# A change to a kernel

A Trainium2 kernel in Tile. Each change is traced through the code before it is run; then its result is given, and at the end why.

## The inputs

From the reference program:

~~~python
D_MODEL = 1024
BATCH = 1
SEQ = 512
DEPTH = 2
CHUNK = 64
EPS = 1e-6
A_HEADS = 4
A_WIDTH = D_MODEL
A_HEAD_DIM = A_WIDTH // A_HEADS
CONV_WIDTH = 4
B_HEADS = 8
B_WIDTH = D_MODEL
B_HEAD_DIM = B_WIDTH // B_HEADS
SB_BLOCK = 128
POOL_WINDOWS = (2, 4, 8, 16)
C_GROUPS = len(POOL_WINDOWS)
C_WIDTH = 2 * D_MODEL
C_GROUP_DIM = C_WIDTH // C_GROUPS
N_EVEN = (DEPTH + 1) // 2
N_ODD = DEPTH // 2
EVEN_SPLITS = [A_WIDTH] * 5 + [A_HEADS] * 2 + [B_WIDTH] * 4
EVEN_IN = sum(EVEN_SPLITS)
EVEN_OUT = A_WIDTH + B_WIDTH
ODD_IN = 2 * C_WIDTH
kernel_name = "hybrid_mlstm_stickbreak_pool_trunk"
_drawn_inputs = setup_inputs
def setup_inputs(seed: int = 0) -> dict:
    key = jax.random.key(seed)
    ks = jax.random.split(key, 14)
    f32 = jnp.float32
    x = jax.random.normal(ks[0], (BATCH, SEQ, D_MODEL), f32)
    pre_norm_g = 1.0 + 0.02 * jax.random.normal(ks[1], (DEPTH, D_MODEL), f32)
    post_norm_g = 1.0 + 0.02 * jax.random.normal(ks[2], (DEPTH, D_MODEL), f32)
    w_in_ab = jax.random.normal(ks[3], (N_EVEN, D_MODEL, EVEN_IN), f32) * D_MODEL ** -0.5
    conv_qk = jax.random.normal(ks[4], (N_EVEN, CONV_WIDTH, 2 * A_WIDTH), f32) * CONV_WIDTH ** -0.5
    bias_i = 0.1 * jax.random.normal(ks[5], (N_EVEN, A_HEADS), f32)
    bias_f = 3.0 + 3.0 * jax.random.uniform(ks[6], (N_EVEN, A_HEADS), f32)
    head_norm_g = 1.0 + 0.02 * jax.random.normal(ks[7], (N_EVEN, A_WIDTH), f32)
    w_out_ab = jax.random.normal(ks[8], (N_EVEN, EVEN_OUT, D_MODEL), f32) * EVEN_OUT ** -0.5
    w_in_c = jax.random.normal(ks[9], (N_ODD, D_MODEL, ODD_IN), f32) * D_MODEL ** -0.5
    pool_w = jax.random.normal(ks[10], (N_ODD, C_GROUPS, C_GROUP_DIM, C_GROUP_DIM), f32) * C_GROUP_DIM ** -0.5
    pool_scale = 1.0 + 0.1 * jax.random.normal(ks[11], (N_ODD, C_WIDTH), f32)
    w_out_c = jax.random.normal(ks[12], (N_ODD, C_WIDTH, D_MODEL), f32) * C_WIDTH ** -0.5
    return {"x": x, "pre_norm_g": pre_norm_g, "post_norm_g": post_norm_g,
            "w_in_ab": w_in_ab, "conv_qk": conv_qk, "bias_i": bias_i, "bias_f": bias_f,
            "head_norm_g": head_norm_g, "w_out_ab": w_out_ab,
            "w_in_c": w_in_c, "pool_w": pool_w, "pool_scale": pool_scale, "w_out_c": w_out_c}
def setup_inputs(seed=0):
    import zlib
    import numpy as np
    out = dict(_drawn_inputs(seed))
    spreads = {}
    factors = {'post_norm_g': 2.75, 'bias_i': 8.0, 'head_norm_g': 4.288}
    for name, (base, spread) in spreads.items():
        noise = np.random.default_rng([zlib.crc32(name.encode()), seed]).standard_normal(out[name].shape)
        drawn = base * np.exp(spread * noise) if base else spread * noise
        out[name] = __import__('jax').numpy.asarray(drawn.astype(out[name].dtype))
    for name, factor in factors.items():
        out[name] = (out[name] * factor).astype(out[name].dtype)
    return out
~~~

## The kernel

This version passes the check below.

~~~python
import concourse.bass as bass
import concourse.tile as tile
from concourse import mybir
from concourse.masks import make_identity
F32 = mybir.dt.float32
F32R = mybir.dt.float32r
AF = mybir.ActivationFunctionType
ALU = mybir.AluOpType
PSUM = bass.MemoryType.PSUM
DRAM = bass.MemoryType.DRAM
NOSYNC = mybir.DependencyInfo(mybir.DependencyClass.NoSync, mybir.DependencyReason.DATA)
P = 128
S = 512
D = 1024
NB = S // P
NWARM = 12
WIDE = 4 * 264
EVEN = tuple(range(8, 16)) + tuple(range(8))
EVEN2 = EVEN[12:] + EVEN[:12]
ODD = tuple(range(16))
ODD2 = ODD[12:] + ODD[:12]
EPS = 1e-6
HA, HB = 4, 8
WINDOWS = (2, 4, 8, 16)
QA, KA, VA, OA, ZA, GI = 0, 1024, 2048, 3072, 4096, 5120
QB, KB, VB, ZB = 5128, 6152, 7176, 8200
ROW = (0, 512, 896, 1152)
EN = 1280
TABLE = {AF.Silu: "silu_and_others", AF.Sigmoid: "sigmoid_and_others",
         AF.Exp: "natural_log_exp_and_others", AF.Ln: "natural_log_exp_and_others",
         AF.Sqrt: "sqrt_and_others"}
def body(nc, tc, x, pre_g, post_g, w_in, conv, b_i, b_f, hn_g, w_out, w_in_c, pool_w,
         pool_scale, w_out_c, out):
    V, A, G, T = nc.vector, nc.scalar, nc.gpsimd, nc.tensor
    base = tc.tile_pool(name="base", bufs=1)
    psum = tc.tile_pool(name="psum", bufs=1, space=PSUM)
    dram = tc.tile_pool(name="dram", bufs=1, space=DRAM)
    with base as base, psum as psum, dram as dram:
        def bank(tag, bufs, name):
            return psum.tile([P, 512], F32, tag=tag, bufs=bufs, name=name)
        def pj(name): return bank("pj", 2, name)
        def sc(name): return bank("sc", 2, name)
        def ac(name): return bank("ac", 2, name)
        def xa(name): return bank("xa", 1, name)
        def xb(name): return bank("xb", 1, name)
        table = {"ins": None, "set": None}
        def link(i):
            if table["ins"] is not None:
                tc.add_manual_dep(i.ins, table["ins"].name, NOSYNC, reason="table order")
            table["ins"] = i.ins
        def act(dst, src, func, **kw):
            if table["set"] != TABLE[func]:
                table["set"] = TABLE[func]
                link(A.preload_act_table_set(TABLE[func]))
            link(A.activation(dst, src, func, **kw))
        def split(src, hi, lo):
            A.activation(hi, src, AF.Copy)
            V.tensor_tensor(lo, src, hi.bitcast(F32), op=ALU.subtract)
        def whl(name):
            return (base.tile([P, WIDE], F32R, tag="wh", bufs=4, name=f"wh_{name}"),
                    base.tile([P, WIDE], F32R, tag="wl", bufs=4, name=f"wl_{name}"))
        def load(parts, a, n, name):
            w32 = base.tile([P, 8 * WIDE // 4], F32, tag="w32", bufs=2, name=f"w32_{name}")
            w = w32[:, :a * n].rearrange("p (a n) -> p a n", a=a)
            for eng, dst, src in parts(w):
                eng.dma_start(dst, src.rearrange("(a p) n -> p a n", p=P))
            return w
        def halves(w, name, into=None):
            a, n = w.shape[1], w.shape[2]
            wh, wl = (t[:, :a * n].rearrange("p (a n) -> p a n", a=a) for t in (into or whl(name)))
            split(w, wh, wl)
            return wh, wl
        def mm3(dst, lhs, rhs, first, last, **kw):
            (ah, al), (bh, bl) = lhs, rhs
            T.matmul(dst, lhsT=ah, rhs=bh, start=first, stop=False, **kw)
            T.matmul(dst, lhsT=ah, rhs=bl, start=False, stop=False, **kw)
            T.matmul(dst, lhsT=al, rhs=bh, start=False, stop=last, **kw)
        hTh = base.tile([P, 8, S], F32R, name="hTh")
        hTl = base.tile([P, 8, S], F32R, name="hTl")
        y32 = base.tile([P, 16, S], F32, name="y32")
        yflat = y32.rearrange("p a n -> p (a n)")
        cT = base.tile([P, NB, HA], F32, name="cT")
        xt0 = [yflat[:, i * D:(i + 1) * D] for i in range(4)]
        xs0 = [yflat[:, (4 + i) * D:(5 + i) * D] for i in range(2)]
        gain0 = yflat[:, 6 * D:7 * D]
        xr = x[0].rearrange("(a p) d -> p a d", p=P)
        for n in range(2):
            nc.sync.dma_start(xt0[0][:, n * 512:n * 512 + 512], xr[:, 0, n * 512:n * 512 + 512])
        nc.sync.dma_start(gain0, pre_g[0].partition_broadcast(P))
        ident = base.tile([P, P], F32, name="ident")
        make_identity(nc, ident)
        warm = xa("warm")
        for i in range(NWARM):
            T.matmul(warm[:, :P], lhsT=ident, rhs=ident, start=True, stop=True)
        ones, neg, tri, mean256 = (base.tile([P, P], F32R, name=n)
                                   for n in ("ones", "neg", "tri", "mean256"))
        one = base.tile([P, P], F32, name="one")
        G.memset(one, 1.0)
        G.tensor_copy(ones, one)
        G.tensor_scalar(neg, one, -1.0, None, op0=ALU.mult)
        G.tensor_scalar(mean256, one, 1.0 / 256.0, None, op0=ALU.mult)
        G.affine_select(one, one, pattern=[[-1, P]], base=0, channel_multiplier=1,
                        compare_op=ALU.is_ge, fill=0.0)
        G.tensor_scalar(tri, one, -1.0, None, op0=ALU.mult)
        eps = base.tile([P, 1], F32, name="eps")
        G.memset(eps, EPS)
        invc = base.tile([P, 16], F32, name="invc")
        for t in range(16):
            G.memset(invc[:, t:t + 1], 1.0 / (t + 1))
        vrow = base.tile([88, P], F32, name="vrow")
        gb = base.tile([4, 2], F32, name="gb")
        vecs = base.tile([P, 88], F32, name="vecs")
        def vectors():
            A.dma_start(vrow[0:64], conv[0].rearrange("k (c p) -> (k c) p", p=P))
            A.dma_start(vrow[64:72], hn_g[0].rearrange("(c p) -> c p", p=P))
            A.dma_start(vrow[72:88], pool_scale[0].rearrange("(c p) -> c p", p=P))
            A.dma_start(gb[:, 0:1], b_i.rearrange("a b -> b a"))
            A.dma_start(gb[:, 1:2], b_f.rearrange("a b -> b a"))
            vps = xa("vps")
            T.transpose(vps[:, :88], vrow, ident[:88, :88])
            V.tensor_copy(vecs, vps[:, :88])
        def cw(k, c): return vecs[:, k * 16 + c:k * 16 + c + 1]
        def hg(c): return vecs[:, 64 + c:65 + c]
        def psc(c): return vecs[:, 72 + c:73 + c]
        def rstd(ss, name):
            q, o = (base.tile([P, 1], F32, tag="rs", bufs=6, name=f"{n}_{name}") for n in "qo")
            act(q, ss, AF.Sqrt, scale=1.0 / D, bias=eps)
            V.reciprocal(o, q)
            return o
        def prenorm(xt, xs, tt, gain, name, parts=1, keep=None):
            ss = base.tile([P, 1], F32, tag="ss", bufs=4, name=f"ss_{name}")
            if parts == 1:
                A.activation(xs, xt, AF.Square, accum_out=ss)
            else:
                s2 = base.tile([P, 2], F32, name=f"s2_{name}")
                for n in range(2):
                    cs = slice(n * 512, n * 512 + 512)
                    A.activation(xs[:, cs], xt[:, cs], AF.Square, accum_out=s2[:, n:n + 1])
                V.tensor_tensor(ss, s2[:, 0:1], s2[:, 1:2], op=ALU.add)
            r = rstd(ss, name)
            for half in range(2):
                hs = slice(half * 512, half * 512 + 512)
                V.scalar_tensor_tensor(xs[:, hs], xt[:, hs], r, gain[:, hs], op0=ALU.mult,
                                       op1=ALU.mult)
                tp = sc(f"tp{half}_{name}")
                for j in range(4):
                    k = half * 4 + j
                    T.transpose(tp[:, j * P:(j + 1) * P], xs[:, k * P:(k + 1) * P], ident)
                dst = (slice(None), slice(half * 4, half * 4 + 4), slice(tt * P, tt * P + P))
                tp = tp.rearrange("p (a n) -> p a n", a=4)
                split(tp, hTh[dst], hTl[dst])
                if keep is not None:
                    A.activation(keep[:, half * 4:half * 4 + 4], tp, AF.Copy)
        def col_load(src, name):
            w = load(lambda t: [(nc.sync, t, src)], 8, 256, name)
            return [lambda i=i: halves(w[:, :, i * P:i * P + P], f"{name}_{i}") for i in range(2)]
        def col_proj(w, ps, n0=0, n1=S):
            for k in range(8):
                mm3(ps[:, n0:n1], (w[0][:, k], w[1][:, k]),
                    (hTh[:, k, n0:n1], hTl[:, k, n0:n1]), k == 0, k == 7)
        def project2(src, name):
            for i, w in enumerate(col_load(src, name)):
                ps = pj(f"ps_{name}_{i}")
                col_proj(w(), ps)
                yield ps
        with tc.tile_pool(name="att", bufs=1) as at:
            def qkt(name): return at.tile([P, S], F32R, tag="qk", bufs=11, name=name)
            def tmp(name): return at.tile([P, S], F32, tag="tmp", bufs=7, name=name)
            def phi(name): return at.tile([P, S], F32R, tag="phi", bufs=4, name=name)
            def plo(name): return at.tile([P, S], F32R, tag="plo", bufs=4, name=name)
            def ozt(name): return at.tile([P, S], F32, tag="oz", bufs=7, name=name)
            def vtile(name):
                return (at.tile([P, NB, 256], F32R, tag="vh", bufs=2, name=f"vh_{name}"),
                        at.tile([P, NB, 256], F32R, tag="vl", bufs=2, name=f"vl_{name}"))
            v01 = [vtile(f"vb{h}") for h in range(2)]
            w01 = []
            def values01(tt):
                ps = pj(f"psv01_{tt}")
                ts = slice(tt * P, tt * P + P)
                for k in range(8):
                    wh, wl = w01[k // 2]
                    mm3(ps, (hTh[:, k, ts], hTl[:, k, ts]), (wh[:, k % 2], wl[:, k % 2]),
                        k == 0, k == 7)
                for h in range(2):
                    split(ps[:, 256 * h:256 * h + 256], v01[h][0][:, tt], v01[h][1][:, tt])
            for tt in range(NB):
                prenorm(xt0[tt], xs0[tt % 2], tt, gain0, f"p0{tt}", 1 if tt else 2)
                if tt == 0:
                    for i in range(2):
                        if i:
                            nc.sync.dma_start(xt0[1], xr[:, 1])
                        w = load(lambda t: [(nc.sync, t[:, 2 * j:2 * j + 2],
                                             w_in[0, 512 * i + 256 * j:512 * i + 256 * j + 256,
                                                  VB:VB + 512]) for j in range(2)], 4, 512, f"v01{i}")
                        w01.extend(halves(w[:, 2 * j:2 * j + 2], f"v01{i}{j}") for j in range(2))
                    for t in range(2, NB):
                        nc.sync.dma_start(xt0[t], xr[:, t])
                else:
                    values01(tt - 1)
            vectors()
            values01(NB - 1)
            gates = at.tile([P, NB, 8], F32, name="gates")
            rdr = dram.tile([4, EN + S], F32, name="rdr")
            def gate_rows():
                def row(off, n): return yflat[0:4, off:off + n]
                def blk(t): return t.rearrange("p (a n) -> p a n", a=NB)
                sb = [blk(row(768 * i, 768)) for i in range(2)]
                mb = [blk(row(1536 + 768 * i, 768)) for i in range(2)]
                f0, ig = row(3072, S), row(3584, S)
                d, m, t1 = blk(f0), blk(ig), mb[1][:, :, 64:]
                rows, en = row(1536, EN), row(0, S)
                ips, fps = sc("ips"), sc("fps")
                for tt in range(NB):
                    T.transpose(ips[0:4, tt * P:tt * P + P], gates[:, tt, 0:4], ident)
                    T.transpose(fps[0:4, tt * P:tt * P + P], gates[:, tt, 4:8], ident)
                V.tensor_scalar(ig, ips[0:4], gb[:, 0:1], None, op0=ALU.add)
                V.tensor_scalar(f0, fps[0:4], gb[:, 1:2], None, op0=ALU.add)
                A.activation(t1, blk(f0), AF.Abs)
                act(t1, t1, AF.Exp, scale=-1.0)
                act(t1, t1, AF.Ln, bias=1.0)
                for t in sb:
                    G.memset(t[:, :, 0:64], 0.0)
                for t in mb:
                    G.memset(t[:, :, 0:64], -1e30)
                V.scalar_tensor_tensor(sb[0][:, :, 64:], blk(f0), 0.0, t1, op0=ALU.min,
                                       op1=ALU.subtract)
                def scan(buf, op):
                    cur = 0
                    for sh in (1, 2, 4, 8, 16, 32, 64):
                        V.tensor_tensor(buf[1 - cur][:, :, 64:], buf[cur][:, :, 64:],
                                        buf[cur][:, :, 64 - sh:192 - sh], op=op)
                        cur = 1 - cur
                    return buf[cur][:, :, 64:]
                b = scan(sb, ALU.add)
                V.tensor_tensor(mb[0][:, :, 64:], blk(ig), b, op=ALU.subtract)
                cr = blk(ig)
                for B in range(NB):
                    V.tensor_scalar(cr[:, B], mb[0][:, B, 64:], b[:, B, 127:128], None, op0=ALU.add)
                cps = sc("cps")
                for B in range(NB):
                    T.transpose(cps[:, 4 * B:4 * B + 4], cr[:, B], ident[:4, :4])
                V.tensor_copy(cT, cps[:, :16].rearrange("p (a n) -> p a n", a=NB))
                mx = scan(mb, ALU.max)
                for B in range(NB):
                    V.scalar_tensor_tensor(m[:, B], mx[:, B], 0.0 if B == 0 else m[:, B - 1, 127:128],
                                           b[:, B], op0=ALU.max, op1=ALU.add)
                V.tensor_tensor(d, b, m, op=ALU.subtract)
                tot = base.tile([4, 1], F32, name="tot")
                V.tensor_tensor(tot, b[:, 1, 127:128], b[:, 2, 127:128], op=ALU.add)
                for s in range(NB):
                    for B in range(s, NB):
                        o = rows[:, ROW[s] + (B - s) * P:ROW[s] + (B - s + 1) * P]
                        if B == s:
                            V.tensor_scalar(o, d[:, B], b[:, B, 127:128], None, op0=ALU.subtract)
                        elif B == s + 1:
                            V.tensor_copy(o, d[:, B])
                        else:
                            t = tot if B == s + 3 else b[:, s + 1, 127:128]
                            V.tensor_scalar(o, d[:, B], t, None, op0=ALU.add)
                nc.sync.dma_start(rdr[:, :EN], rows)
                def floor():
                    act(blk(en), m, AF.Exp, scale=-1.0)
                    nc.sync.dma_start(rdr[:, EN:], en)
                return floor
            def conv_silu(ps, c, name):
                acc, u = ozt(f"cv_{name}"), ozt(f"u_{name}")
                A.activation(u, ps, AF.Copy)
                A.activation(acc, ps, AF.Copy, scale=cw(3, c))
                for j in range(1, 4):
                    V.scalar_tensor_tensor(acc[:, j:], u[:, :S - j], cw(3 - j, c), acc[:, j:],
                                           op0=ALU.mult, op1=ALU.add)
                act(acc, acc, AF.Silu)
                h, l = qkt(f"h_{name}"), qkt(f"l_{name}")
                V.tensor_copy(h, acc)
                V.tensor_tensor(l, acc, h.bitcast(F32), op=ALU.subtract)
                return h, l
            def values(col, name, with_gates=False):
                vh, vl = vtile(name)
                n = 264 if with_gates else 256
                def parts(t):
                    yield nc.sync, t[:, :, :256], w_in[0, :, col:col + 256]
                    if with_gates:
                        yield A, t[:, :, 256:], w_in[0, :, GI:GI + 8]
                w8 = load(parts, 8, n, name)
                w = [halves(w8[:, 4 * j:4 * j + 4], f"{name}{j}") for j in range(2)]
                for tt in range(NB):
                    ps = pj(f"psv_{name}{tt}")
                    for k in range(8):
                        wh, wl = w[k // 4]
                        ts = slice(tt * P, tt * P + P)
                        mm3(ps[:, :n], (hTh[:, k, ts], hTl[:, k, ts]),
                            (wh[:, k % 4], wl[:, k % 4]), k == 0, k == 7)
                    split(ps[:, :256], vh[:, tt], vl[:, tt])
                    if with_gates:
                        V.tensor_copy(gates[:, tt], ps[:, 256:n])
                return vh, vl
            def raw2(col, name):
                out = []
                for i, ps in enumerate(project2(w_in[0, :, col:col + 256], name)):
                    out.append(ozt(f"r_{name}_{i}"))
                    A.activation(out[-1], ps, AF.Copy)
                return out
            def mlstm(h, q, k, v, bc):
                num = [ac(f"num{h}{j}") for j in range(2)]
                den = xa(f"den{h}")
                for si in range(NB):
                    t0 = P * si
                    n0 = min(t0, 256)
                    s = sc(f"s{h}{si}")
                    for j in range(2):
                        mm3(s[:, n0:], tuple(a[:, t0:t0 + P] for a in k[j]),
                            tuple(a[:, n0:] for a in q[j]), j == 0, j == 1)
                    w = tmp(f"w{h}{si}")
                    act(w[:, t0:], bc[:, ROW[si]:ROW[si] + S - t0], AF.Exp,
                        bias=cT[:, si, h:h + 1])
                    V.scalar_tensor_tensor(w[:, t0:], s[:, t0:], 1.0 / 16.0, w[:, t0:],
                                           op0=ALU.mult, op1=ALU.mult)
                    ph, pl = phi(f"ph{h}{si}"), plo(f"pl{h}{si}")
                    if n0 < t0:
                        G.memset(ph[:, n0:t0].bitcast(F32), 0.0)
                        G.memset(pl[:, n0:t0].bitcast(F32), 0.0)
                    split(w[:, t0:], ph[:, t0:], pl[:, t0:])
                    first, last = si == 0, si == NB - 1
                    for j in range(2):
                        mm3(num[j][:, n0:], tuple(a[:, si, j * P:j * P + P] for a in v),
                            (ph[:, n0:], pl[:, n0:]), first, last)
                    if si == 0:
                        total = w
                    else:
                        G.tensor_tensor(total[:, t0:], total[:, t0:], w[:, t0:], op=ALU.add)
                ph, pl = phi(f"dh{h}"), plo(f"dl{h}")
                split(total, ph, pl)
                T.matmul(den, lhsT=ones, rhs=ph, start=True, stop=False)
                T.matmul(den, lhsT=ones, rhs=pl, start=False, stop=True)
                return num, den
            def mlstm_out(h, num, den, bc, o, z):
                dd = tmp(f"dd{h}")
                A.activation(dd, den, AF.Abs)
                V.tensor_tensor(dd, dd, bc[:, EN:], op=ALU.max)
                A.activation(dd, dd, AF.Square, scale=EPS ** 0.5)
                mn = xb(f"mn{h}")
                for j in range(2):
                    act(o[j], o[j], AF.Sigmoid)
                us, squares = [], []
                for j in range(2):
                    us.append(tmp(f"u{h}{j}"))
                    squares.append(tmp(f"u2{h}{j}"))
                    V.tensor_tensor(us[j], num[j], o[j], op=ALU.mult)
                    A.activation(squares[j], us[j], AF.Square)
                V.tensor_tensor(squares[0], squares[0], squares[1], op=ALU.add)
                ph, pl = phi(f"uh{h}"), plo(f"ul{h}")
                split(squares[0], ph, pl)
                T.matmul(mn, lhsT=mean256, rhs=ph, start=True, stop=False)
                T.matmul(mn, lhsT=mean256, rhs=pl, start=False, stop=True)
                V.tensor_tensor(dd, mn, dd, op=ALU.add)
                act(dd, dd, AF.Sqrt)
                V.reciprocal(dd, dd)
                for j in range(2):
                    c = 2 * h + j
                    act(z[j], z[j], AF.Silu)
                    V.scalar_tensor_tensor(us[j], us[j], hg(c), dd, op0=ALU.mult, op1=ALU.mult)
                    V.tensor_tensor(y32[:, c], us[j], z[j], op=ALU.mult)
            KW = dict(skip_group_check=True)
            class Stick:
                def __init__(self, h, q, k, v, vc, o):
                    self.h, self.q, self.k, self.v, self.vc, self.o = h, q, k, v, vc, o
                    self.sp, self.zp = {}, {}
                def scores(self, si, tag):
                    t0 = P * si
                    n0 = min(t0, 256)
                    self.zp[si] = zp = tag(f"z{self.h}{si}")
                    mm3(zp[:, n0:], tuple(a[:, t0:t0 + P] for a in self.k),
                        tuple(a[:, n0:] for a in self.q), True, True)
                    self.sp[si] = a = tmp(f"a{self.h}{si}")
                    A.activation(a[:, t0:], zp[:, t0:], AF.Abs)
                def soft_exp(self, si):
                    a = self.sp[si][:, P * si:]
                    act(a, a, AF.Exp, scale=-1.0)
                def soft_ln(self, si):
                    t0 = P * si
                    a = self.sp[si]
                    act(a[:, t0:], a[:, t0:], AF.Ln, bias=1.0)
                    V.scalar_tensor_tensor(a[:, t0:], self.zp[si][:, t0:], 0.0, a[:, t0:],
                                           op0=ALU.max, op1=ALU.add)
                    G.affine_select(a[:, t0:t0 + P], a[:, t0:t0 + P], pattern=[[1, P]], base=-1,
                                    channel_multiplier=-1, compare_op=ALU.is_ge, fill=0.0)
                def sums(self, si):
                    h, t0 = self.h, P * si
                    p0 = t0 + P
                    zp, sp = self.zp[si], self.sp[si]
                    prev = self.sp.get(si + 1)
                    if si == NB - 1:
                        T.matmul(zp[:, t0:], lhsT=tri[:, :].bitcast(F32), rhs=sp[:, t0:],
                                 start=False, stop=True, **KW)
                        return
                    if si == NB - 2:
                        T.matmul(zp[:, p0:], lhsT=neg[:, :].bitcast(F32), rhs=prev[:, p0:],
                                 start=False, stop=False, **KW)
                    else:
                        rh, rl = phi(f"rh{h}{si}"), plo(f"rl{h}{si}")
                        split(prev[:, p0:], rh[:, p0:], rl[:, p0:])
                        T.matmul(zp[:, p0:], lhsT=neg, rhs=rh[:, p0:], start=False, stop=False, **KW)
                        T.matmul(zp[:, p0:], lhsT=neg, rhs=rl[:, p0:], start=False, stop=False, **KW)
                    sh, sl = phi(f"sh{h}{si}"), plo(f"sl{h}{si}")
                    split(sp[:, t0:], sh[:, t0:], sl[:, t0:])
                    T.matmul(zp[:, t0:], lhsT=tri, rhs=sh[:, t0:], start=False, stop=False, **KW)
                    T.matmul(zp[:, t0:], lhsT=tri, rhs=sl[:, t0:], start=False, stop=True, **KW)
                    if si:
                        V.tensor_tensor(sp[:, p0:], sp[:, p0:], prev[:, p0:], op=ALU.add)
                def weigh(self, si):
                    h, t0 = self.h, P * si
                    n0 = min(t0, 256)
                    own = self.zp[si][:, t0:t0 + P]
                    V.tensor_scalar(own, own, 0.0, None, op0=ALU.min)
                    w = tmp(f"A{h}{si}")
                    act(w[:, t0:], self.zp[si][:, t0:], AF.Exp)
                    G.affine_select(w[:, t0:t0 + P], w[:, t0:t0 + P], pattern=[[1, P]], base=-1,
                                    channel_multiplier=-1, compare_op=ALU.is_ge, fill=0.0)
                    ph, pl = phi(f"Ah{h}{si}"), plo(f"Al{h}{si}")
                    if n0 < t0:
                        G.memset(ph[:, n0:t0].bitcast(F32), 0.0)
                        G.memset(pl[:, n0:t0].bitcast(F32), 0.0)
                    split(w[:, t0:], ph[:, t0:], pl[:, t0:])
                    mm3(self.o[:, n0:], tuple(t[:, si, self.vc:self.vc + P] for t in self.v),
                        (ph[:, n0:], pl[:, n0:]), si == NB - 1, si == 0, **KW)
                def close(self, z):
                    V.tensor_tensor(y32[:, 8 + self.h], self.o, z, op=ALU.mult)
            def stick_pair(pair, tags):
                def first(si, t):
                    for s, tag in zip(pair, t):
                        s.scores(si, tag)
                    for s in pair:
                        s.soft_exp(si)
                    for s in pair:
                        s.soft_ln(si)
                def second(si):
                    for s in pair:
                        s.sums(si)
                    for s in pair:
                        s.weigh(si)
                for si in range(NB - 1, -1, -1):
                    first(si, tags[si % 2])
                    if si < NB - 1:
                        second(si + 1)
                second(0)
            def heads_b(u):
                q, k = [], []
                for j, ps in enumerate(project2(w_in[0, :, QB + 256 * u:QB + 256 * u + 256], f"qb{u}")):
                    q.append((qkt(f"qbh{u}{j}"), qkt(f"qbl{u}{j}")))
                    A.activation(q[j][0], ps, AF.Copy, scale=P ** -0.5)
                    V.scalar_tensor_tensor(q[j][1], ps, P ** -0.5, q[j][0].bitcast(F32),
                                           op0=ALU.mult, op1=ALU.subtract)
                for j, ps in enumerate(project2(w_in[0, :, KB + 256 * u:KB + 256 * u + 256], f"kb{u}")):
                    k.append((qkt(f"kbh{u}{j}"), qkt(f"kbl{u}{j}")))
                    split(ps, *k[j])
                v = v01[u] if u < 2 else values(VB + 256 * u, f"vb{u}", u == 2)
                return [Stick(2 * u + j, q[j], k[j], v, j * P, ac(f"o{2 * u + j}"))
                        for j in range(2)]
            def out_tile(steps, ps, a):
                ends = steps[-1][2]
                for group in ([(s, (n,)) for n in range(2) for s in steps] if ends else
                              [(s, (0, 1)) for s in steps]):
                    ((wh, wl), (yh, yl), last, first), ns = group
                    ta = slice(a * P, a * P + P)
                    for l, r in ((yh, wh), (yh, wl), (yl, wh)):
                        for n in ns:
                            T.matmul(ps[a][n], lhsT=l[:, ta], rhs=r[:, 0, n * 512:n * 512 + 512],
                                     start=(first and l is yh and r is wh), stop=(last and l is yl))
            def y_split(half, c, tiles, name):
                y = [t.rearrange("p (a n) -> p a n", a=2) for t in tiles]
                split(y32[:, c:c + 2, half * 256:half * 256 + 256], y[0], y[1])
                return [(y[0][:, i], y[1][:, i]) for i in range(2)]
            def out_steps(wsrc, half, ps, tiles, name, order, held=None, into=None, ready=None,
                          stag=None, after=None):
                kept, late = {}, []
                for i, c in enumerate(order):
                    if i % 2 == 0:
                        y = ready if i == 0 and ready else y_split(half, c, tiles(f"{name}{half}{c}"), name)
                    w = (held or {}).get(c)
                    if w is None:
                        if i % 2 == 0:
                            w2 = load(lambda t: [(nc.sync, t, wsrc[c * P:c * P + 256])], 2, D,
                                      f"wo_{name}{half}{c}")
                        w = halves(w2[:, c % 2:c % 2 + 1], f"wo_{name}{half}{c}", (into or {}).get(c))
                    if c in (into or {}) or i >= 12:
                        kept[c] = w
                    step = (w, y[c % 2], i == 15, i == 0)
                    if stag is None or i < stag:
                        for a in range(2):
                            out_tile([step], ps, a)
                    else:
                        late.append(step)
                if late:
                    for a in range(2):
                        out_tile(late, ps, a)
                        after(a)
                return kept
            for u in range(HB // 2):
                pair = heads_b(u)
                stick_pair(pair, ((sc, sc), (xa, xb)))
                z = raw2(ZB + 256 * u, f"zb{u}")
                if u == 2:
                    den_floor = gate_rows()
                if u == 3:
                    den_floor()
                for j in range(2):
                    act(z[j], z[j], AF.Silu)
                    pair[j].close(z[j])
            for h in range(HA):
                if h == 0:
                    v = values(VA, "va0")
                q, k = ([conv_silu(ps, co + 2 * h + j, f"{off}_{2 * h + j}") for j, ps in
                         enumerate(project2(w_in[0, :, off + 256 * h:off + 256 * h + 256],
                                            f"qa{off}_{h}"))] for off, co in ((QA, 0), (KA, 8)))
                bc = at.tile([P, EN + S], F32, tag="bc", bufs=1, name=f"bc{h}")
                nc.sync.dma_start(bc, rdr[h].partition_broadcast(P))
                for s in range(NB):
                    t = bc[:, ROW[s]:ROW[s] + P]
                    G.affine_select(t, t, pattern=[[1, P]], base=0, channel_multiplier=-1,
                                    compare_op=ALU.is_ge, fill=-1e30)
                if h:
                    v = values(VA + 256 * h, f"va{h}")
                num, den = mlstm(h, q, k, v, bc)
                o = raw2(OA + 256 * h, f"oa{h}")
                z = raw2(ZA + 256 * h, f"za{h}")
                mlstm_out(h, num, den, bc, o, z)
            ps0 = [[sc("op00"), sc("op01")], [pj("op10"), pj("op11")]]
            held = out_steps(w_out[0], 0, ps0, lambda n: (qkt(f"yh_{n}"), qkt(f"yl_{n}")), "e", EVEN)
        def post(ps, sq, gain, res, dst, name, store=None):
            ss = base.tile([P, 2], F32, tag="ss2", bufs=2, name=f"ss2_{name}")
            for n in range(2):
                cs = slice(n * 512, n * 512 + 512)
                A.activation(sq[:, cs], ps[n], AF.Square, accum_out=ss[:, n:n + 1])
                V.tensor_tensor(dst[:, cs], ps[n], gain[:, cs], op=ALU.mult)
            s1 = base.tile([P, 1], F32, tag="ss", bufs=4, name=f"s1_{name}")
            V.tensor_tensor(s1, ss[:, 0:1], ss[:, 1:2], op=ALU.add)
            r = rstd(s1, f"po_{name}")
            for n in range(2):
                cs = slice(n * 512, n * 512 + 512)
                V.scalar_tensor_tensor(dst[:, cs], dst[:, cs], r, res[:, cs], op0=ALU.mult,
                                       op1=ALU.add)
                if store is not None:
                    nc.sync.dma_start(store[:, cs], dst[:, cs])
        with tc.tile_pool(name="odd", bufs=1) as od:
            def gains(g, name):
                t = big(name)
                nc.sync.dma_start(t, g.partition_broadcast(P))
                return t
            def big(name, dtype=F32): return od.tile([P, D], dtype, tag="big", bufs=8, name=name)
            def ytiles(n):
                return (od.tile([P, S], F32R, tag="phi", bufs=5, name=f"yh_{n}"),
                        od.tile([P, S], F32R, tag="plo", bufs=5, name=f"yl_{n}"))
            ready = y_split(1, EVEN2[0], ytiles("first"), "e")
            xn = od.tile([P, NB, D], F32, name="xn")
            gpo, gpr = gains(post_g[0], "g_post0"), gains(pre_g[1], "g_pre1")
            def finish_even(ps, tt):
                xt = big(f"xe{tt}")
                nc.sync.dma_start(xt, xr[:, tt])
                t = big(f"xse{tt}")
                post(ps, t, gpo, xt, xn[:, tt], f"e{tt}")
                n0 = tt % 2 * P
                prenorm(xn[:, tt], t, tt, gpr, f"p1{tt}", 1,
                        y32[:, tt // 2 * 8:tt // 2 * 8 + 8, n0:n0 + P])
            for a in range(2):
                finish_even(ps0[a], a)
            ps1 = [[xa("op20"), xb("op21")], [ac("op30"), ac("op31")]]
            out_steps(w_out[0], 1, ps1, ytiles, "e", EVEN2, held, None, ready, 14,
                      lambda a: finish_even(ps1[a], 2 + a))
            def quarter(k, n): return y32[:, 8 * n + 4 * k:8 * n + 4 * k + 4, 0:256]
            def hblock(k, n):
                ix = (slice(None), slice(4 * k, 4 * k + 4), slice(256 * n, 256 * n + 256))
                return hTh[ix], hTl[ix]
            hs = {"11": hblock(0, 0), "21": hblock(1, 0), "22": hblock(1, 1)}
            def ws(name): return od.tile([P, 8, P], F32, tag="ws", bufs=3, name=name)
            def hidden_sums():
                raw = {}
                b11, b21, b12, b22 = quarter(0, 0), quarter(1, 0), quarter(0, 1), quarter(1, 1)
                for n in ("d3", "d1", "n2", "t4"):
                    raw[n] = ws(f"raw_{n}").rearrange("p a n -> p (a n)").rearrange("p (a n) -> p a n", a=4)
                    hs[n] = [big(f"{n}{e}", F32R).rearrange("p (a n) -> p a n", a=4) for e in "hl"]
                    if n == "d3":
                        V.tensor_tensor(raw[n], b22, b12, op=ALU.subtract)
                    elif n == "d1":
                        V.tensor_tensor(raw[n], b11, b12, op=ALU.subtract)
                    elif n == "n2":
                        V.scalar_tensor_tensor(raw[n], raw["d3"], -1.0, b11, op0=ALU.mult, op1=ALU.subtract)
                    else:
                        V.scalar_tensor_tensor(raw[n], raw["n2"], -1.0, b21, op0=ALU.mult, op1=ALU.subtract)
                    split(raw[n], *hs[n])
            def strassen2(src, name, dsts, silu=False):
                w = load(lambda t: [(nc.sync, t, src)], 8, 256, name)
                a11, a12, a21, a22 = (w[:, 4 * k:4 * k + 4, m * P:m * P + P]
                                      for m in range(2) for k in range(2))
                sums = [ws(f"ws{i}_{name}") for i in range(2)]
                s1, s2, s3, s4 = sums[0][:, 4:], sums[0][:, :4], sums[1][:, :4], sums[1][:, 4:]
                G.tensor_tensor(s1, a21, a22, op=ALU.add)
                G.tensor_tensor(s2, s1, a11, op=ALU.add)
                G.tensor_tensor(s3, a11, a21, op=ALU.add)
                G.tensor_tensor(s4, a12, s2, op=ALU.add)
                first = halves(w[:, :, :P], f"{name}_a")
                second = halves(sums[0], f"{name}_b")
                third = halves(sums[1], f"{name}_c")
                fourth = halves(a22, f"{name}_d")
                def product(ps, wt, k0, b, start, stop):
                    (wh, wl), (bh, bl) = wt, hs[b]
                    for k in range(4):
                        mm3(ps, (wh[:, k0 + k], wl[:, k0 + k]), (bh[:, k], bl[:, k]),
                            start and k == 0, stop and k == 3, skip_group_check=True)
                def part(i): return od.tile([P, 256], F32, tag="part", bufs=4, name=f"pt{i}_{name}")
                pa, pb, pe = (f(f"ps{n}_{name}")[:, :256] for f, n in ((pj, "a"), (xa, "b"), (xb, "e")))
                t1, t2, t5 = part(1), part(2), part(5)
                product(pa, first, 0, "11", True, True)
                A.activation(t1, pa, AF.Copy)
                product(pb, first, 4, "21", True, True)
                V.tensor_tensor(dsts[0][:, :256], pb, t1, op=ALU.add)
                product(pa, second, 0, "n2", False, True)
                A.activation(t2, pa, AF.Copy)
                product(pe, second, 4, "d1", True, True)
                A.activation(t5, pe, AF.Copy)
                product(pa, third, 0, "d3", False, True)
                V.scalar_tensor_tensor(dsts[1][:, 256:], pa, -1.0, t5, op0=ALU.mult, op1=ALU.subtract)
                product(pe, third, 4, "22", False, True)
                V.tensor_tensor(dsts[0][:, 256:], pe, t2, op=ALU.add)
                product(pa, fourth, 0, "t4", False, True)
                if silu:
                    act(dsts[0], dsts[0], AF.Silu)
                    act(dsts[1][:, 256:], dsts[1][:, 256:], AF.Silu)
                    act(dsts[1][:, :256], pa, AF.Silu, scale=-1.0)
                else:
                    A.activation(dsts[1][:, :256], pa, AF.Copy, scale=-1.0)
            for g, w in enumerate(WINDOWS):
                pooled = []
                cur4 = []
                for j in range(4):
                    c = 4 * g + j
                    cur = od.tile([P, 16 + S], F32, tag="win", bufs=6, name=f"p_{c}")
                    G.memset(cur[:, :16], 0.0)
                    cur4.append(cur)
                wsrc = [w_in_c[0, :, 512 * g + 256 * i:512 * g + 256 * i + 256] for i in range(2)]
                if g == 0:
                    wj = [t() for i in range(2) for t in col_load(wsrc[i], f"p{g}{i}")]
                    for j, n0 in ((j, n0) for n0 in (0, 256) for j in range(4)):
                        ps = pj(f"ps_p{4 * g + j}_{n0}")
                        col_proj(wj[j], ps, n0, n0 + 256)
                        A.activation(cur4[j][:, 16 + n0:16 + n0 + 256], ps[:, n0:n0 + 256], AF.Copy)
                    hidden_sums()
                else:
                    for i in range(2):
                        strassen2(wsrc[i], f"p{g}{i}", [t[:, 16:] for t in cur4[2 * i:2 * i + 2]])
                for j in range(4):
                    c = 4 * g + j
                    cur = cur4[j]
                    p32 = cur[:, 16:]
                    sh = 1
                    while sh < w:
                        nx = od.tile([P, 16 + S], F32, tag="win", bufs=6, name=f"p_{c}_{sh}")
                        if 2 * sh < w:
                            G.memset(nx[:, :16], 0.0)
                        V.tensor_tensor(nx[:, 16:], cur[:, 16:], cur[:, 16 - sh:16 + S - sh],
                                        op=ALU.add)
                        cur, sh = nx, 2 * sh
                    sm = cur[:, 16:]
                    e = w - 1
                    G.tensor_tensor(sm[:, :e], sm[:, :e], invc[:, :e], op=ALU.mult)
                    G.tensor_tensor(sm[:, :e], sm[:, :e], p32[:, :e], op=ALU.subtract)
                    V.scalar_tensor_tensor(sm[:, e:], sm[:, e:], 1.0 / w, p32[:, e:], op0=ALU.mult,
                                           op1=ALU.subtract)
                    ph = od.tile([P, S], F32R, tag="phi", bufs=5, name=f"pph{c}")
                    pl = od.tile([P, S], F32R, tag="plo", bufs=5, name=f"ppl{c}")
                    split(sm, ph, pl)
                    pooled.append((ph, pl))
                sz = []
                for i in range(2):
                    pair = [od.tile([P, S], F32, tag="sz", bufs=4, name=f"sz{4 * g + 2 * i + j}")
                            for j in range(2)]
                    strassen2(w_in_c[0, :, 2048 + 512 * g + 256 * i:2304 + 512 * g + 256 * i],
                              f"z{g}{i}", pair, True)
                    sz.extend(pair)
                w4 = load(lambda t: [(nc.sync, t, pool_w[0, g])], 4, 512, f"pw{g}")
                pw = [halves(w4[:, 2 * i:2 * i + 2], f"pw{g}{i}") for i in range(2)]
                for e in range(4):
                    c = 4 * g + e
                    ps = ac(f"mx{c}")
                    for k in range(4):
                        wh, wl = pw[k // 2]
                        mm3(ps, (wh[:, k % 2, e * P:e * P + P], wl[:, k % 2, e * P:e * P + P]),
                            pooled[k], k == 0, k == 3)
                    V.scalar_tensor_tensor(y32[:, c], ps, psc(c), sz[e], op0=ALU.mult, op1=ALU.mult)
            gpo1 = gains(post_g[1], "g_post1")
            outr = out[0].rearrange("(a p) d -> p a d", p=P)
            def finish_odd(ps, tt):
                t, q = big(f"xo{tt}"), big(f"xq{tt}")
                post(ps, q, gpo1, xn[:, tt], t, f"o{tt}", outr[:, tt])
            ps0 = [[xa("oq00"), xb("oq01")], [sc("oq10"), sc("oq11")]]
            into = {c: tuple(t[:, 2 * i:2 * i + 2].rearrange("p a n -> p (a n)") for t in (hTh, hTl))
                    for i, c in enumerate(ODD[8:12])}
            held = out_steps(w_out_c[0], 0, ps0, ytiles, "o", ODD, into=into)
            for a in range(2):
                finish_odd(ps0[a], a)
            ps1 = [[pj("oq20"), pj("oq21")], [ac("oq30"), ac("oq31")]]
            out_steps(w_out_c[0], 1, ps1, ytiles, "o", ODD2, held, None, None, 12,
                      lambda a: finish_odd(ps1[a], 2 + a))
_INS = ["x", "pre_norm_g", "post_norm_g", "w_in_ab", "conv_qk", "bias_i", "bias_f",
        "head_norm_g", "w_out_ab", "w_in_c", "pool_w", "pool_scale", "w_out_c"]
_OUTS = [((1, 512, 1024), "float32")]
def kernel(**inputs):
    import numpy as _np
    import concourse.bacc as _bacc
    from concourse.bass_utils import run_bass_kernel_spmd as _run
    nc = _bacc.Bacc("TRN2", target_bir_lowering=False, num_devices=1,
                    dynamic_dma_scratch_size=1024)
    arrays, args = {}, []
    for n in _INS:
        a = _np.ascontiguousarray(inputs[n])
        arrays[f"in_{n}"] = a
        args.append(nc.dram_tensor(f"in_{n}", a.shape, mybir.dt.from_np(a.dtype),
                                   kind="ExternalInput").ap())
    for i, (s, d) in enumerate(_OUTS):
        args.append(nc.dram_tensor(f"out_{i}", s, mybir.dt.from_np(_np.dtype(d)),
                                   kind="ExternalOutput").ap())
    with tile.TileContext(nc, schedule_with_timeline_sim=True) as tc:
        body(nc, tc, *args)
    r = _run(nc, [arrays], core_ids=[0])
    return r.results[0]["out_0"]
~~~

## The check

Each version is built for the chip and then run in the instruction-level simulator with its race detector on. The run must end, and the outputs must be finite and agree with the reference within bounds. A version can fail by a data race, a semaphore race, a deadlock, NaN or inf, wrong values, a read of memory that it has not written, or a refusal by the build. The simulator fills memory that was never written with NaN and refuses most reads of bytes that still belong to an earlier tile. Tile gives a tile its slot at its first write; tiles of one tag take their slots in the order in which the code first writes them, while other ready work may be reordered; a deadlock over slots is found when the kernel is built.

## Change 1, to the kernel above

~~~diff
--- before.py
+++ after.py
@@ -587,6 +587,14 @@
                     else:
                         V.scalar_tensor_tensor(raw[n], raw["n2"], -1.0, b21, op0=ALU.mult, op1=ALU.subtract)
                     split(raw[n], *hs[n])
+            def halves_dma(w, name):
+                n = w.shape[1] * w.shape[2]
+                wh, wl = (t[:, :n] for t in whl(name))
+                w = w.rearrange("p a n -> p (a n)")
+                A.activation(wl, w, AF.Copy, scale=-1.0)
+                A.activation(wh, w, AF.Copy)
+                G.dma_start(wl, w, accum_op=ALU.add)
+                return tuple(t.rearrange("p (a n) -> p a n", n=P) for t in (wh, wl))
             def strassen2(src, name, dsts, silu=False):
                 w = load(lambda t: [(nc.sync, t, src)], 8, 256, name)
                 a11, a12, a21, a22 = (w[:, 4 * k:4 * k + 4, m * P:m * P + P]
@@ -598,15 +606,14 @@
                 G.tensor_tensor(s3, a11, a21, op=ALU.add)
                 G.tensor_tensor(s4, a12, s2, op=ALU.add)
                 first = halves(w[:, :, :P], f"{name}_a")
-                second = halves(sums[0], f"{name}_b")
-                third = halves(sums[1], f"{name}_c")
+                second, third = (halves_dma(t, f"{name}_{n}") for t, n in zip(sums, "bc"))
                 fourth = halves(a22, f"{name}_d")
                 def product(ps, wt, k0, b, start, stop):
                     (wh, wl), (bh, bl) = wt, hs[b]
                     for k in range(4):
                         mm3(ps, (wh[:, k0 + k], wl[:, k0 + k]), (bh[:, k], bl[:, k]),
                             start and k == 0, stop and k == 3, skip_group_check=True)
-                def part(i): return od.tile([P, 256], F32, tag="part", bufs=4, name=f"pt{i}_{name}")
+                def part(i): return od.tile([P, 256], F32, tag="part", bufs=3, name=f"pt{i}_{name}")
                 pa, pb, pe = (f(f"ps{n}_{name}")[:, :256] for f, n in ((pj, "a"), (xa, "b"), (xb, "e")))
                 t1, t2, t5 = part(1), part(2), part(5)
                 product(pa, first, 0, "11", True, True)
@@ -633,7 +640,7 @@
                 cur4 = []
                 for j in range(4):
                     c = 4 * g + j
-                    cur = od.tile([P, 16 + S], F32, tag="win", bufs=6, name=f"p_{c}")
+                    cur = od.tile([P, 16 + S], F32, tag="win", bufs=5, name=f"p_{c}")
                     G.memset(cur[:, :16], 0.0)
                     cur4.append(cur)
                 wsrc = [w_in_c[0, :, 512 * g + 256 * i:512 * g + 256 * i + 256] for i in range(2)]
@@ -653,7 +660,7 @@
                     p32 = cur[:, 16:]
                     sh = 1
                     while sh < w:
-                        nx = od.tile([P, 16 + S], F32, tag="win", bufs=6, name=f"p_{c}_{sh}")
+                        nx = od.tile([P, 16 + S], F32, tag="win", bufs=5, name=f"p_{c}_{sh}")
                         if 2 * sh < w:
                             G.memset(nx[:, :16], 0.0)
                         V.tensor_tensor(nx[:, 16:], cur[:, 16:], cur[:, 16 - sh:16 + S - sh],
@@ -708,7 +715,7 @@
     import concourse.bacc as _bacc
     from concourse.bass_utils import run_bass_kernel_spmd as _run
     nc = _bacc.Bacc("TRN2", target_bir_lowering=False, num_devices=1,
-                    dynamic_dma_scratch_size=1024)
+                    dynamic_dma_scratch_size=4096)
     arrays, args = {}, []
     for n in _INS:
         a = _np.ascontiguousarray(inputs[n])
~~~

### Trace

1. The diff, hunk by hunk.
 - A new `halves_dma` takes a pair from `whl` (tags "wh"/"wl", 4 slots each), writes `wl` and `wh` on the scalar engine, then issues an accumulating DMA on the gpsimd queue from `w` into `wl`.
 - In `strassen2`, `second` and `third` now come from `halves_dma` on `sums[0]` and `sums[1]` (tag "ws", [P, 8, 128] F32).
 - Tag "part" goes from 4 slots to 3 ([P, 256] F32).
 - Tag "win" goes from 6 slots to 5 ([P, 528] F32), at both sites that create it.
 - `dynamic_dma_scratch_size` goes from 1024 to 4096.

2. Arithmetic of `halves_dma`. `A.activation(wl, w, AF.Copy, scale=-1.0)` puts the rounded −w in `wl`, and `A.activation(wh, w, AF.Copy)` puts the rounded w in `wh`. Rounding is symmetric in sign, so `wl` = −`wh`. The DMA then adds w, which gives w − `wh`, the value that `V.tensor_tensor(lo, src, hi.bitcast(F32), op=ALU.subtract)` makes in `split`. The values match.

3. Is the DMA legal on its queue? It adds a float32 source into a float32r destination, which is both a cast and an accumulate. The Trainium skill's DMA page allows both only on the software descriptor path, issued from GpSimd, and `G.dma_start` is on that path. Source and destination are SBUF, [128, 1024] each. The destination names each element once, so the page's warning about repeated destination elements does not apply.

4. Who writes `wl` before the accumulate reads it, and can another access slip in between? The activation on `wl` covers all 1024 columns and is the only earlier write to the tile. The DMA depends on it and on the gpsimd writes of `s1` to `s4`, and the matmuls through `wl` read after the DMA. These accesses all go through pool tiles, so dependency tracking places the semaphores. The page warns that an accumulate must not run beside another access to the same bytes; the only other accesses are that earlier write and those later reads, both ordered. This closes.

5. The rearranges. `w` is [P, 8, 128], so n = 8·128 = 1024, below `WIDE` = 1056. The return splits 1024 into 8 blocks of 128, and `product` indexes `wh[:, k0 + k]` with k0 + k up to 7. In bounds.

6. Order of the "wh"/"wl" tiles in one `strassen2`: a, b, c, d. That is four tiles in four slots. All four are live until their products, and within a group the next call's `a` can take the slot of this call's `a` after its last matmul. The generator is unpacked into `second, third` before `fourth`, so the order of first writes is kept.

7. Tag "part" at 3 slots. One call makes `t1`, `t2`, `t5`, three tiles. Their first writes come in the order t1, t2, t5. The next call's t1 takes the old t1's slot, whose last reader is `V.tensor_tensor(dsts[0][:, :256], pb, t1, op=ALU.add)`, a line that needs no later "part" tile. The last readers of t2 and t5 need no later "part" tile either. No cycle here.

8. Space. The base pool holds 33792 (wh, wl) + 16896 (w32) + 32768 (hTh, hTl) + 32768 (y32) + about 4576 of small tiles = 120800 bytes per partition. The odd pool before: phi/plo 20480, big 32768, xn 16384, ws 12288, win 12672, part 4096, sz 8192 = 106880, in all 227680 against about 229376 − 1024 = 228352. After: win 10560 and part 3072, so 103744, in all 224544 against about 229376 − 4096 = 225280. That leaves a few hundred bytes. The att pool: qk 22528, tmp 14336, phi and plo 16384, oz 14336, vh and vl 16384, gates 128, bc 7168 = 91264, in all 212064. Both scopes fit.

9. Tag "win" at 5 slots: can the window chain still move? Each group first creates four tiles with `G.memset(cur[:, :16], 0.0)`, so `p_c` for the four j hold four slots. Then, per j, the loop `while sh < w` makes `nx` tiles. `p32 = cur[:, 16:]` is read again after the loop, in the two subtractions, so `p_c` stays live through its whole chain.

10. Group 0, w = 2. j = 0: sh = 1 makes one `nx` in the fifth slot, then sh = 2 ends the loop. After the subtractions and `split(sm, ph, pl)`, both `p_0` and its `nx` are free. j = 1 to 3 go the same way with more room. Group 0 is fine with 5.

11. Group 1, w = 4. The slots hold p_4, p_5, p_6, p_7. j = 0, sh = 1: `nx` p_4_1 takes the fifth slot (memset, since 2 < 4), then is written from p_4. sh = 2: p_4_2 has no memset since 4 < 4 is false; its first write is `V.tensor_tensor(nx[:, 16:], cur[:, 16:], cur[:, 16 - sh:16 + S - sh], op=ALU.add)`, which reads p_4_1. It needs a sixth slot.

12. Can any of the five be released first? p_4_1 is read by the very instruction that needs the slot. p_4 is read by the subtractions of `p32`, which act on `sm`, and `sm` is p_4_2. p_5, p_6 and p_7 are read by the chains of j = 1, 2, 3, and p_5's chain starts with p_5_1, a tile of the same tag that the code first writes after p_4_2. So reordering other ready work cannot free a slot, because the order within the tag is fixed. The wait closes on itself.

13. The old count of 6 covers exactly the four `p_c` and two `nx`; for w = 8 and w = 16 the need is the same, since the older `nx` is free once the next is written. Five is one short from group 1 on, on every schedule.

14. Weighing. The accumulating DMA, the "part" tag and the space sums close. The "win" tag gives a cycle that does not depend on timing, and slot cycles are found when the kernel is built, before any value is computed. The one thing that could come ahead is a builder objection to the accumulate's mixed float32/float32r operands, and no printed line shows one. The forecast is a deadlock over the slots of "win", at p_4_2 in the second pooling group.

Verdict before the run: it deadlocks (chance of passing: 3 in 100).

### Result

The version deadlocked.

~~~text
DeadlockException: Deadlock detected!
Tile g_post1_7994 (needed by I-7995, InstDMACopy from kernel.py::547) is waiting for a slot of tag 'big' of pool 'odd' (bufs=8); all of that tag's slots are held by d1h_5718, d1l_5719, d3h_5712, d3l_5713, n2h_5724, n2l_5725, t4h_5730, t4l_5731.
Tile p_4_2_6349 (needed by I-6350, InstTensorTensor from kernel.py::666) is waiting for a slot of tag 'win' of pool 'odd' (bufs=5); all of that tag's slots are held by p_4_1_6346, p_4_6092, p_5_6094, p_6_6096, p_7_6098.
Tile w32_z21_7157 (needed by I-7158, InstDMACopy from kernel.py::66) is waiting for a slot of tag 'w32' of pool 'base' (bufs=2); all of that tag's slots are held by w32_p21_6845, w32_z20_7030.
Tile wh_p21_b_6857 (needed by I-6860, InstActivation from kernel.py::595) is waiting for a slot of tag 'wh' of pool 'base' (bufs=4); all of that tag's slots are held by wh_p20_d_6744, wh_p21_a_6853, wh_pw10_6650, wh_pw11_6654.
Tile wl_p21_b_6858 (needed by I-6859, InstActivation from kernel.py::594) is waiting for a slot of tag 'wl' of pool 'base' (bufs=4); all of that tag's slots are held by wl_p20_d_6745, wl_p21_a_6854, wl_pw10_6651, wl_pw11_6655.
Tile psb_p21_6872 (needed by I-6890, InstMatmult from kernel.py::75) is waiting for a slot of tag 'xa' of pool 'psum' (bufs=1); all of that tag's slots are held by psb_p20_6749.
Tile pt1_p21_6874 (needed by I-6889, InstActivation from kernel.py::620) is waiting for a slot of tag 'part' of pool 'odd' (bufs=3); all of that tag's slots are held by pt1_p20_6751, pt2_p20_6752, pt5_p20_6753.
Tile ws1_z20_7033 (needed by I-7036, InstTensorTensor from kernel.py::606) is waiting for a slot of tag 'ws' of pool 'odd' (bufs=3); all of that tag's slots are held by ws0_p21_6847, ws0_z20_7032, ws1_p21_6848.
If the tiles on a line above must be live at the same time, raise bufs= for their tag or give some of them another tag.
  line 728, in kernel: with tile.TileContext(nc, schedule_with_timeline_sim=True) as tc:
~~~

## Trying a fix

Steps 11 and 12 found it: p_4_2_6349 waits while p_4_1, p_4, p_5, p_6 and p_7 hold all five "win" slots. A sixth slot adds 2112 bytes, against a few hundred spare; dropping one 2048-byte "plo" slot pays, keeping "part" and the scratch as changed.

~~~diff
--- before.py
+++ after.py
@@ -550,5 +550,5 @@
             def ytiles(n):
                 return (od.tile([P, S], F32R, tag="phi", bufs=5, name=f"yh_{n}"),
-                        od.tile([P, S], F32R, tag="plo", bufs=5, name=f"yl_{n}"))
+                        od.tile([P, S], F32R, tag="plo", bufs=4, name=f"yl_{n}"))
             ready = y_split(1, EVEN2[0], ytiles("first"), "e")
             xn = od.tile([P, NB, D], F32, name="xn")
@@ -641,5 +641,5 @@
                 for j in range(4):
                     c = 4 * g + j
-                    cur = od.tile([P, 16 + S], F32, tag="win", bufs=5, name=f"p_{c}")
+                    cur = od.tile([P, 16 + S], F32, tag="win", bufs=6, name=f"p_{c}")
                     G.memset(cur[:, :16], 0.0)
                     cur4.append(cur)
@@ -661,5 +661,5 @@
                     sh = 1
                     while sh < w:
-                        nx = od.tile([P, 16 + S], F32, tag="win", bufs=5, name=f"p_{c}_{sh}")
+                        nx = od.tile([P, 16 + S], F32, tag="win", bufs=6, name=f"p_{c}_{sh}")
                         if 2 * sh < w:
                             G.memset(nx[:, :16], 0.0)
@@ -674,5 +674,5 @@
                                            op1=ALU.subtract)
                     ph = od.tile([P, S], F32R, tag="phi", bufs=5, name=f"pph{c}")
-                    pl = od.tile([P, S], F32R, tag="plo", bufs=5, name=f"ppl{c}")
+                    pl = od.tile([P, S], F32R, tag="plo", bufs=4, name=f"ppl{c}")
                     split(sm, ph, pl)
                     pooled.append((ph, pl))
~~~

Six "win" slots hold four p_c and two chain tiles. "plo" needs four in a pooling group, released by that group's matmuls, and at most two for deferred output steps, so four close no cycle. The total is 224544 + 2112 − 2048 = 224608 of about 225280, leaving a few hundred bytes. What remains open is the accumulating DMA into a float32r tile: a build refusal or a descriptor-space fault there could have been hidden. That weighs more than the slots. Chance of passing: 77 in 100.

The patched version passed the check.

The run confirms that six "win" slots with four "plo" slots build, fit and give right values, and that the accumulating DMA holds in the simulator; the patched version was not run on a chip. The patch cures the deadlock. It takes back the cut of "win" to five slots and gives up one "plo" slot, so a new low half may have to wait for an older one; it keeps every other part of the change. No run tested the "plo" hunks alone.

## Why change 1 failed

The rule is the one stated in the check: a slot is given at first write, and tiles of a tag are first written in code order. A tile whose first write reads the tile before it in the same tag therefore needs both slots at once, on top of every slot held for later readers. Before the change the sixth "win" slot met that need.

On a chip. The build stops while the instructions are being ordered, so no program exists and nothing reaches a chip.

The trace in hindsight. Steps 11 and 12 decided it, and step 13's count of six is borne out. Step 8's sums recount: 224544 against about 225280, a few hundred bytes left; with six "win" slots and four "plo" slots, 224608, so a few hundred are still left. The patched version keeps `halves_dma`, three "part" slots and the scratch of 4096, so the accumulate into a float32r tile and that tag, closed in steps 2 to 4 and 7, hold in the simulator; step 14's doubt about mixed operands is settled for the build. The accumulate on a chip: not run.

To carry over. When a change lowers `bufs` of a tag whose tiles form a chain, count the tiles live at the instruction that reads one and first writes the next, together with those held for later readers, on every trip of the loop and in every group, not only the first.
